# Order of the Vector engine's work inside the scan loop: the deferred gating and norm steps and the weight split placed relative to the y and state updates

A Trainium2 kernel in raw Bass, reviewed for correctness before it was run.

## The reference

~~~python
import math
import jax, jax.numpy as jnp
from jax import lax
import numpy as np
D_MODEL = 1024
BATCH = 1
SEQ = 512
DEPTH = 2
N_A_LAYERS = DEPTH // 2
N_B_LAYERS = DEPTH - N_A_LAYERS
EXPAND = 2
D_INNER = EXPAND * D_MODEL
SSM_HEAD_DIM = 64
SSM_HEADS = D_INNER // SSM_HEAD_DIM
SSM_GROUPS = 8
D_STATE = 128
CONV_K = 4
CHUNK = 128
CONV_DIM = D_INNER + 2 * SSM_GROUPS * D_STATE
IN_PROJ_DIM = D_INNER + CONV_DIM + SSM_HEADS
WINDOWS = (128, 512, 2048)
DILATIONS = (1, 4, 16)
N_ATTN_GROUPS = len(WINDOWS)
HEAD_DIM = 64
N_Q_HEADS = D_MODEL // HEAD_DIM
N_KV_HEADS = 4
Q_WIDTH = N_ATTN_GROUPS * N_Q_HEADS * HEAD_DIM
KV_WIDTH = N_ATTN_GROUPS * N_KV_HEADS * HEAD_DIM
O_WIDTH = N_Q_HEADS * HEAD_DIM
ATTN_BLOCK = 128
ATTN_SCALE = HEAD_DIM ** -0.5
MLP_HIDDEN = 4 * D_MODEL
NORM_EPS = 1e-6
GATED_NORM_EPS = 1e-5
kernel_name = "yoco_mamba2_dilated_attn_hybrid"
def rms_norm(x, eps=NORM_EPS):
    xf = x.astype(jnp.float32)
    return (xf * lax.rsqrt(jnp.mean(xf * xf, axis=-1, keepdims=True) + eps)).astype(x.dtype)
def ada_params(c, w, b, n):
    return jnp.split(jax.nn.silu(c) @ w + b, n, axis=-1)
def modulate(x, shift, scale):
    return rms_norm(x) * (1 + scale[:, None, :]) + shift[:, None, :]
def sq_relu_mlp(h, w1, w2):
    a = jax.nn.relu(h @ w1)
    return (a * a) @ w2
def causal_depthwise_conv(u, w, b):
    out = lax.conv_general_dilated(
        u, w[:, None, :], window_strides=(1,), padding=[(CONV_K - 1, 0)],
        dimension_numbers=('NWC', 'WIO', 'NWC'), feature_group_count=u.shape[-1])
    return out + b
def ssd_chunked(xh, dt, A, Bm, Cm):
    b, s, h, p = xh.shape
    g, n = Bm.shape[2], Bm.shape[3]
    r = h // g
    nc, l = s // CHUNK, CHUNK
    X = (xh.astype(jnp.float32) * dt[..., None]).reshape(b, nc, l, g, r, p)
    a_cs = jnp.cumsum((dt * A).reshape(b, nc, l, g, r), axis=2)
    Bc = Bm.astype(jnp.float32).reshape(b, nc, l, g, n)
    Cc = Cm.astype(jnp.float32).reshape(b, nc, l, g, n)
    causal = jnp.tril(jnp.ones((l, l), dtype=bool))[None, None, :, :, None, None]
    seg = a_cs[:, :, :, None] - a_cs[:, :, None, :]
    Lmat = jnp.exp(jnp.where(causal, seg, -jnp.inf))
    CB = jnp.einsum('bclgn,bcsgn->bclsg', Cc, Bc)
    y_diag = jnp.einsum('bclsg,bclsgr,bcsgrp->bclgrp', CB, Lmat, X)
    decay_to_end = jnp.exp(a_cs[:, :, -1:] - a_cs)
    chunk_states = jnp.einsum('bclgn,bclgr,bclgrp->bcgrpn', Bc, decay_to_end, X)
    chunk_decay = jnp.exp(a_cs[:, :, -1])
    def step(state, inp):
        st, dec = inp
        return state * dec[..., None, None] + st, state
    init = jnp.zeros((b, g, r, p, n), jnp.float32)
    _, prev_states = lax.scan(step, init, (jnp.moveaxis(chunk_states, 1, 0), jnp.moveaxis(chunk_decay, 1, 0)))
    prev_states = jnp.moveaxis(prev_states, 0, 1)
    y_off = jnp.einsum('bclgn,bcgrpn,bclgr->bclgrp', Cc, prev_states, jnp.exp(a_cs))
    return (y_diag + y_off).reshape(b, s, h, p)
def mamba2_mixer(h, w_in, conv_w, conv_b, dt_bias, A_log, D_skip, norm_w, w_out):
    b, s, _ = h.shape
    zxbcdt = h @ w_in
    z = zxbcdt[..., :D_INNER]
    xBC = zxbcdt[..., D_INNER:D_INNER + CONV_DIM]
    dt = zxbcdt[..., D_INNER + CONV_DIM:]
    xBC = jax.nn.silu(causal_depthwise_conv(xBC, conv_w, conv_b))
    xs = xBC[..., :D_INNER].reshape(b, s, SSM_HEADS, SSM_HEAD_DIM)
    Bm = xBC[..., D_INNER:D_INNER + SSM_GROUPS * D_STATE].reshape(b, s, SSM_GROUPS, D_STATE)
    Cm = xBC[..., D_INNER + SSM_GROUPS * D_STATE:].reshape(b, s, SSM_GROUPS, D_STATE)
    dt = jax.nn.softplus(dt.astype(jnp.float32) + dt_bias.astype(jnp.float32))
    A = -jnp.exp(A_log.astype(jnp.float32))
    y = ssd_chunked(xs, dt, A, Bm, Cm)
    y = y + D_skip.astype(jnp.float32)[:, None] * xs.astype(jnp.float32)
    y = y.reshape(b, s, D_INNER).astype(h.dtype) * jax.nn.silu(z)
    y = rms_norm(y.reshape(b, s, SSM_GROUPS, D_INNER // SSM_GROUPS), GATED_NORM_EPS).reshape(b, s, D_INNER)
    return (y * norm_w) @ w_out
def dilated_window_attention(q, k, v, dilation):
    b, s, hq, dh = q.shape
    hkv = k.shape[2]
    rep = hq // hkv
    L = s // dilation
    steps = (WINDOWS[DILATIONS.index(dilation)]) // dilation
    nb = -(-L // ATTN_BLOCK)
    Lp = nb * ATTN_BLOCK
    def to_residue(t):
        t = t.reshape(b, L, dilation, *t.shape[2:]).swapaxes(1, 2).reshape(b * dilation, L, *t.shape[2:])
        return jnp.pad(t, [(0, 0), (0, Lp - L)] + [(0, 0)] * (t.ndim - 2))
    qb = to_residue(q).reshape(-1, nb, ATTN_BLOCK, hkv, rep, dh)
    kb = to_residue(k).reshape(-1, nb, ATTN_BLOCK, hkv, dh)
    vb = to_residue(v).reshape(-1, nb, ATTN_BLOCK, hkv, dh)
    def with_prev(t):
        prev = jnp.pad(t, [(0, 0), (1, 0), (0, 0), (0, 0), (0, 0)])[:, :-1]
        return jnp.concatenate([prev, t], axis=2)
    k_ext, v_ext = with_prev(kb), with_prev(vb)
    scores = jnp.einsum('znqhrd,znkhd->znhrqk', qb, k_ext).astype(jnp.float32) * ATTN_SCALE
    qi = jnp.arange(ATTN_BLOCK)[:, None]
    kj = jnp.arange(2 * ATTN_BLOCK)[None, :]
    dist = ATTN_BLOCK + qi - kj
    key_pos = jnp.arange(nb)[:, None, None] * ATTN_BLOCK - ATTN_BLOCK + kj[None]
    mask = (dist >= 0)[None] & (dist <= steps)[None] & (key_pos >= 0)
    scores = jnp.where(mask[None, :, None, None], scores, -jnp.inf)
    m = jnp.max(scores, axis=-1, keepdims=True)
    pr = jnp.exp(scores - m)
    den = jnp.sum(pr, axis=-1, keepdims=True)
    lse = (m + jnp.log(den))[..., 0]
    out = jnp.einsum('znhrqk,znkhd->znqhrd', pr / den, v_ext.astype(jnp.float32))
    out = out.reshape(-1, Lp, hq, dh)[:, :L]
    lse = jnp.transpose(lse, (0, 1, 4, 2, 3)).reshape(-1, Lp, hq)[:, :L]
    def from_residue(t):
        return t.reshape(b, dilation, L, *t.shape[2:]).swapaxes(1, 2).reshape(b, s, *t.shape[2:])
    return from_residue(out), from_residue(lse)
def shared_kv(x, c, kv_ada_w, kv_ada_b, kv_w, k_norm):
    b, s, _ = x.shape
    shift, scale = ada_params(c, kv_ada_w, kv_ada_b, 2)
    kv = modulate(x, shift, scale) @ kv_w
    k = kv[..., :KV_WIDTH].reshape(b, s, N_ATTN_GROUPS, N_KV_HEADS, HEAD_DIM)
    v = kv[..., KV_WIDTH:].reshape(b, s, N_ATTN_GROUPS, N_KV_HEADS, HEAD_DIM)
    k = rms_norm(k) * k_norm[:, None, :]
    return k, v
def dilated_mixture_mixer(h, k_sh, v_sh, w_q, q_norm, w_o):
    b, s, _ = h.shape
    q = (h @ w_q).reshape(b, s, N_ATTN_GROUPS, N_Q_HEADS, HEAD_DIM)
    q = rms_norm(q) * q_norm[:, None, :]
    outs, lses = [], []
    for g in range(N_ATTN_GROUPS):
        o_g, l_g = dilated_window_attention(q[:, :, g], k_sh[:, :, g], v_sh[:, :, g], DILATIONS[g])
        outs.append(o_g)
        lses.append(l_g)
    w = jax.nn.softmax(jnp.stack(lses), axis=0)
    o = jnp.einsum('gbsh,gbshd->bshd', w, jnp.stack(outs))
    return o.reshape(b, s, O_WIDTH).astype(h.dtype) @ w_o
def setup_inputs(seed: int = 0) -> dict:
    key = jax.random.key(seed)
    ks = jax.random.split(key, 32)
    def nrm(k, shape, scale):
        return jax.random.normal(k, shape, jnp.float32) * scale
    NA, NB = N_A_LAYERS, N_B_LAYERS
    ada_scale = 0.5 * D_MODEL ** -0.5
    dt0 = jnp.exp(jax.random.uniform(ks[7], (NA, SSM_HEADS), jnp.float32, math.log(1e-3), math.log(1e-1)))
    return {
        'x': nrm(ks[0], (BATCH, SEQ, D_MODEL), 1.0),
        'c': nrm(ks[1], (BATCH, D_MODEL), 1.0),
        'a_ada_w': nrm(ks[2], (NA, D_MODEL, 6 * D_MODEL), ada_scale),
        'a_ada_b': nrm(ks[3], (NA, 6 * D_MODEL), 0.01),
        'a_w_in': nrm(ks[4], (NA, D_MODEL, IN_PROJ_DIM), D_MODEL ** -0.5),
        'a_conv_w': nrm(ks[5], (NA, CONV_K, CONV_DIM), CONV_K ** -0.5),
        'a_conv_b': nrm(ks[6], (NA, CONV_DIM), 0.01),
        'a_dt_bias': dt0 + jnp.log(-jnp.expm1(-dt0)),
        'a_A_log': jnp.log(jax.random.uniform(ks[8], (NA, SSM_HEADS), jnp.float32, 1.0, 16.0)),
        'a_D': 1.0 + nrm(ks[9], (NA, SSM_HEADS), 0.1),
        'a_norm_w': 1.0 + nrm(ks[10], (NA, D_INNER), 0.05),
        'a_w_out': nrm(ks[11], (NA, D_INNER, D_MODEL), D_INNER ** -0.5),
        'a_mlp_w1': nrm(ks[12], (NA, D_MODEL, MLP_HIDDEN), D_MODEL ** -0.5),
        'a_mlp_w2': nrm(ks[13], (NA, MLP_HIDDEN, D_MODEL), MLP_HIDDEN ** -0.5),
        'kv_ada_w': nrm(ks[14], (D_MODEL, 2 * D_MODEL), ada_scale),
        'kv_ada_b': nrm(ks[15], (2 * D_MODEL,), 0.01),
        'kv_w': nrm(ks[16], (D_MODEL, 2 * KV_WIDTH), D_MODEL ** -0.5),
        'k_norm': 1.0 + nrm(ks[17], (N_ATTN_GROUPS, HEAD_DIM), 0.05),
        'b_ada_w': nrm(ks[18], (NB, D_MODEL, 6 * D_MODEL), ada_scale),
        'b_ada_b': nrm(ks[19], (NB, 6 * D_MODEL), 0.01),
        'b_w_q': nrm(ks[20], (NB, D_MODEL, Q_WIDTH), D_MODEL ** -0.5),
        'b_q_norm': 1.0 + nrm(ks[21], (NB, N_ATTN_GROUPS, HEAD_DIM), 0.05),
        'b_w_o': nrm(ks[22], (NB, O_WIDTH, D_MODEL), O_WIDTH ** -0.5),
        'b_mlp_w1': nrm(ks[23], (NB, D_MODEL, MLP_HIDDEN), D_MODEL ** -0.5),
        'b_mlp_w2': nrm(ks[24], (NB, MLP_HIDDEN, D_MODEL), MLP_HIDDEN ** -0.5),
    }
def reference(x, c, a_ada_w, a_ada_b, a_w_in, a_conv_w, a_conv_b, a_dt_bias, a_A_log, a_D,
              a_norm_w, a_w_out, a_mlp_w1, a_mlp_w2, kv_ada_w, kv_ada_b, kv_w, k_norm,
              b_ada_w, b_ada_b, b_w_q, b_q_norm, b_w_o, b_mlp_w1, b_mlp_w2):
    k_sh, v_sh = None, None
    for layer in range(DEPTH):
        if layer < N_A_LAYERS:
            i = layer
            sh_m, sc_m, g_m, sh_f, sc_f, g_f = ada_params(c, a_ada_w[i], a_ada_b[i], 6)
            x = x + g_m[:, None, :] * mamba2_mixer(
                modulate(x, sh_m, sc_m), a_w_in[i], a_conv_w[i], a_conv_b[i], a_dt_bias[i],
                a_A_log[i], a_D[i], a_norm_w[i], a_w_out[i])
            x = x + g_f[:, None, :] * sq_relu_mlp(modulate(x, sh_f, sc_f), a_mlp_w1[i], a_mlp_w2[i])
            if layer == N_A_LAYERS - 1:
                k_sh, v_sh = shared_kv(x, c, kv_ada_w, kv_ada_b, kv_w, k_norm)
        else:
            j = layer - N_A_LAYERS
            sh_m, sc_m, g_m, sh_f, sc_f, g_f = ada_params(c, b_ada_w[j], b_ada_b[j], 6)
            x = x + g_m[:, None, :] * dilated_mixture_mixer(
                modulate(x, sh_m, sc_m), k_sh, v_sh, b_w_q[j], b_q_norm[j], b_w_o[j])
            x = x + g_f[:, None, :] * sq_relu_mlp(modulate(x, sh_f, sc_f), b_mlp_w1[j], b_mlp_w2[j])
    return x
_drawn_inputs = setup_inputs
def setup_inputs(seed=0):
    import zlib
    import numpy as np
    out = dict(_drawn_inputs(seed))
    spreads = {}
    factors = {'a_ada_b': 3.154,
     'a_conv_b': 8.0,
     'a_D': 3.491,
     'a_norm_w': 3.877,
     'kv_ada_b': 8.0,
     'k_norm': 8.0,
     'b_ada_b': 4.148,
     'b_q_norm': 8.0}
    for name, (base, spread) in spreads.items():
        noise = np.random.default_rng([zlib.crc32(name.encode()), seed]).standard_normal(out[name].shape)
        drawn = base * np.exp(spread * noise) if base else spread * noise
        out[name] = __import__('jax').numpy.asarray(drawn.astype(out[name].dtype))
    for name, factor in factors.items():
        out[name] = (out[name] * factor).astype(out[name].dtype)
    return out
~~~

## The kernel before

This version passed the check below.

Parts that the change does not touch are left out, as marked.

~~~python
import concourse.bass as bass
from concourse import mybir
from contextlib import ExitStack
F32 = mybir.dt.float32
F32R = mybir.dt.float32r
ALU = mybir.AluOpType
ACT = mybir.ActivationFunctionType
AX = mybir.AxisListType
P = 128
D = 1024
KT = D // P
S = 512
DI = 2 * D
GROUPS = 8
HEADS = 32
HPG = HEADS // GROUPS
NCH = 4
L = S // NCH
HD = 64
TAPS = 4
HID = 4 * D
NG = 3
QH = 16
KVH = 4
REP = QH // KVH
DIL = (1, 4, 16)
NEG = -1.0e30
EPS = 1e-6
GEPS = 1e-5
SLOTS = 4
CW = 256
UNROLL = 4
# ... lines 33 to 58 left out
def trunk(nc, ins, out, stop=None):
    ctx = ExitStack()
    with ctx:
# ... lines 62 to 71 left out
        def pb(name, shape):
            return ctx.enter_context(nc.psum_tensor(name, shape, F32))
        def sem(name):
            return ctx.enter_context(nc.semaphore(name))
# ... lines 76 to 91 left out
        LAST = prev.m0 + prev.chunks
# ... lines 93 to 122 left out
        ADA = {"x": (ada_a, 1, 16), "bc": (ada_a, 2, 32), "m1a": (ada_kv, 0, 96), "m2a": (ada_b, 0, 48),
               "m1b": (ada_b, 1, 64), "m2b": (ada_b, 2, 80)}
        SH_M, SC_M, G_M, SH_F, SC_F, G_F = range(0, 48, 8)
# ... lines 126 to 151 left out
        MISC = cursor[0]
# ... lines 153 to 185 left out
        cs_dram = nc.dram_tensor("cs_dram", (NCH, GROUPS, HPG, L), F32, kind="Internal").ap()
# ... lines 187 to 203 left out
        PS = [pb(f"PS{n}", [P, S]) for n in range(8)]
        BANK = PS[0:4]
        NB, MB = PS[4], PS[5]
# ... lines 207 to 223 left out
        NORM_OF = {"init": 0, "out": 1, "m2b": 2, "o": 3}
        HID0 = {"m1a": 0, "m1b": 16, "n1a": 32, "n1b": 48}
        CREDIT = {"hid_ready": 2, "mt_ready": 2, "yps_ready": 2, "y_out": 1, "y_ready": 1, "z_ready": 3,
                  "groot_ready": 2, "cb_ready": 1, "cs_ready": 1, "state_ready": 1, "conv_sum": 3, "relu_ready": 3,
                  "masked": 2, "pt_ps": 2, "pt0_ready": 2, "pt1_ready": 1, "pv_ready": 5, "o_kept": 2, "stat_kept": 1}
        POOL_IN, ROWS_IN = 16 * 4, 16 * 11
        CONV0 = {"x": 0, "bc": 16}
        block = ctx.enter_context(nc.Block())
        END = {"A0": "bc", "A1": "out", "A2": "m2b"}.get(stop)
        ACTIVE = []
# ... lines 234 to 237 left out
        NEXT = dict(zip(ACTIVE, ACTIVE[1:]))
# ... lines 239 to 262 left out
            spread(0, 0)
            spread(1, 0)
            pool.wait_ge(s_["conv_ready"], 4 * GROUPS)
            def group(g):
                for c in range(NCH):
                    it = NCH * g + c
                    pool.wait_ge(ab_in[c % 2], 32 * g + 16 * (c // 2 + 1))
                    wait(pool, "mt_ready", it - 1)
                    pool.tensor_tensor(seg[:, c % 2], ab[:, c % 2],
                                       negm[:, :].unsqueeze(1).broadcast_to([P, HPG, L]), ALU.add).then_inc(s_["seg_ready"], 1)
                    if c:
                        n = (NCH - 1) * g + c
                        pool.wait_ge(s_["ecs_ready"], n)
                        wait(pool, "yps_ready", it - 1)
                        pool.tensor_tensor(c_dec[:, c % 2], ab[:, c % 2],
                                           conv[:, 4 * g + 3, c * L:(c + 1) * L].unsqueeze(1).broadcast_to([P, HPG, L]),
                                           ALU.mult).then_inc(s_["cs_ready"], 1)
                        wait(pool, "cs_ready", n)
                    else:
                        pool.wait_ge(s_["seg_ready"], it + 1)
                    if c < 2:
                        spread(c + 2, g)
                    elif not (isinstance(g, int) and g == GROUPS - 1):
                        spread(c - 2, g + 1)
            with pool.Fori(0, GROUPS - 1) as g:
                group(g)
            group(GROUPS - 1)
        def conv_tile(name, i, u, t):
            if name == "x":
                return 2 * UNROLL * i + 2 * u + t, 4 * UNROLL * i + 4 * u + t
            return 2 * GROUPS + 2 * UNROLL * i + 2 * u + t, i + 4 * (2 * u + t) + 2
        def step_sizes_act(act):
            wait(act, "dt_ps", 1)
            wait(act, "pool_in", POOL_IN)
            nc.scalar.activation(dt_T[:, :], PS[6][0:HEADS, :], ACT.Identity, bias=dt_bias[:, 0:1]).then_inc(s_["dt_T_ready"], 1)
            nc.scalar.activation(a_exp[:, :], a_exp[:, :], ACT.Exp).then_inc(s_["aexp_ready"], 1)
            wait(act, "e_in", 1)
            nc.scalar.activation(sp_e[:, :], sp_p[:, :], ACT.Exp, scale=-1.0).then_inc(s_["e_ready"], 1)
            wait(act, "dec_in", 1)
            nc.scalar.activation(sp_e[:, :], sp_z[:, :], ACT.Exp).then_inc(s_["dec_ready"], 1)
            nc.scalar.activation(dtab[:, 3].rearrange("p c g h -> p (c g h)"), sp_zz[:, :], ACT.Exp).then_inc(s_["dec_ready"], 1)
        def step_sizes_vec(v, own):
            flat = dtab[:, :, :, :, :].rearrange("p k c g h -> p k (c g h)")
            v.wait_ge(s_["pool_in"], POOL_IN)
            own.mark(nc.vector.memset(dtw_hi[:, :, :].bitcast(F32), 0.0))
            own.link(nc.vector.memset(dtw_lo[:, :, :].bitcast(F32), 0.0))
            own.link(nc.vector.tensor_copy(dtw_hi[:, :, 0:HEADS], dt_w[:, :, :]))
            nc.vector.tensor_tensor(dtw_lo[:, :, 0:HEADS], dt_w[:, :, :], dtw_hi[:, :, 0:HEADS].bitcast(F32),
                                    ALU.subtract).then_inc(s_["dtw_ready"], 1)
            v.wait_ge(s_["dt_t"], 1)
            own.link(nc.vector.tensor_copy(sp_v[:, :], PS[7][:, 0:P]))
            nc.vector.scalar_tensor_tensor(out=sp_p[:, :], in0=sp_v[:, :], scalar=-1.0, in1=sp_v[:, :],
                                           op0=ALU.mult, op1=ALU.max).then_inc(s_["e_in"], 1)
            v.wait_ge(s_["e_ready"], 1)
            own.link(nc.vector.tensor_scalar(sp_z[:, :], sp_e[:, :], 2.0, None, ALU.add))
            own.link(nc.vector.reciprocal(sp_z[:, :], sp_z[:, :]))
            own.link(nc.vector.tensor_tensor(sp_z[:, :], sp_z[:, :], sp_e[:, :], ALU.mult))
            own.link(nc.vector.tensor_tensor(sp_zz[:, :], sp_z[:, :], sp_z[:, :], ALU.mult))
            own.link(nc.vector.tensor_scalar(sp_p[:, :], sp_zz[:, :], 1.0 / 15, None, ALU.mult))
            for n in (13, 11, 9, 7, 5, 3):
                own.link(nc.vector.scalar_tensor_tensor(out=sp_p[:, :], in0=sp_p[:, :], scalar=1.0 / n, in1=sp_zz[:, :],
                                                        op0=ALU.add, op1=ALU.mult))
            own.link(nc.vector.scalar_tensor_tensor(out=sp_p[:, :], in0=sp_p[:, :], scalar=1.0, in1=sp_z[:, :],
                                                    op0=ALU.add, op1=ALU.mult))
            own.link(nc.vector.tensor_scalar(sp_v[:, :], sp_v[:, :], 0.0, None, ALU.max))
            own.link(nc.vector.scalar_tensor_tensor(out=flat[:, 0], in0=sp_p[:, :], scalar=2.0, in1=sp_v[:, :],
                                                    op0=ALU.mult, op1=ALU.add))
            v.wait_ge(s_["aexp_ready"], 1)
            nc.vector.scalar_tensor_tensor(out=dt_a[:, :].rearrange("p (c h) -> p c h", c=NCH),
                                           in0=flat[:, 0].rearrange("p (c h) -> p c h", c=NCH), scalar=-1.0,
                                           in1=a_exp[:, :].unsqueeze(1).broadcast_to([P, NCH, HEADS]),
                                           op0=ALU.mult, op1=ALU.mult).then_inc(s_["dtA_ready"], 1)
            v.wait_ge(s_["cum_ready"], 1)
            nc.vector.tensor_copy(sp_v[:, :], PS[7][:, P:2 * P]).then_inc(s_["cs_sb"], 1)
            own.link(nc.vector.tensor_scalar(flat[:, 1], PS[7][:, P:2 * P], -1.0, None, ALU.mult))
            own.link(nc.vector.tensor_copy(sp_zz[:, :], PS[7][:, 2 * P:3 * P]))
            nc.vector.tensor_tensor(sp_z[:, :], sp_zz[:, :], flat[:, 1], ALU.add).then_inc(s_["dec_in"], 1)
            v.wait_ge(s_["cs_tt"], 1)
            nc.vector.tensor_copy(cs_T[:, :], PS[6][:, 0:P]).then_inc(s_["cs_T_ready"], 1)
            v.wait_ge(s_["d_ps"], 1)
            own.link(nc.vector.tensor_copy(dcol[:, :, 0], MB[:, 0:2 * GROUPS]))
            v.wait_ge(s_["dec_ready"], 2)
            nc.vector.tensor_tensor(flat[:, 2], flat[:, 0], sp_e[:, :], ALU.mult).then_inc(s_["dtab_ready"], 1)
        def step_sizes_pe(pe):
            pe.wait_ge(s_["dtw_ready"], 1)
            pe.wait_ge(s_["pool_in"], POOL_IN)
            for k in range(KT):
                for w, x in ((dtw_hi, h_hi), (dtw_hi, h_lo), (dtw_lo, h_hi)):
                    last = nc.tensor.matmul(PS[6][:, :], w[:, k], x[:, k], start=(k == 0 and w is dtw_hi and x is h_hi),
                                            stop=(k == KT - 1 and w is dtw_lo))
            last.then_inc(s_["dt_ps"], 1)
            pe.wait_ge(s_["dt_T_ready"], 1)
            for c in range(NCH):
                last = nc.tensor.transpose(PS[7][:, c * HEADS:(c + 1) * HEADS], dt_T[:, c * L:(c + 1) * L], ident[0:HEADS, 0:HEADS])
            last.then_inc(s_["dt_t"], 1)
            pe.wait_ge(s_["dtA_ready"], 1)
            nc.tensor.matmul(PS[7][:, P:2 * P], tri[:, :], dt_a[:, :], start=True, stop=True)
            nc.tensor.matmul(PS[7][:, 2 * P:3 * P], ones[:, :], dt_a[:, :], start=True, stop=True).then_inc(s_["cum_ready"], 1)
            pe.wait_ge(s_["cs_sb"], 1)
            nc.tensor.transpose(PS[6][:, 0:P], sp_v[:, :], ident[:, :]).then_inc(s_["cs_tt"], 1)
            nc.tensor.matmul(MB[:, 0:2 * GROUPS], half[:, :], d_row[:, :], start=True, stop=True).then_inc(s_["d_ps"], 1)
        def lag_act(act, g, gp, c):
            if c == 0:
                for t in range(2):
                    wait(act, "yz_ready", 2 * g + t + 1)
                    nc.scalar.activation(g_sq[:, t], conv[:, 4 * g + t], ACT.Square).then_inc(s_["gsq_ready"], 1)
            if c == 1:
                wait(act, "gms_ready", g + 1)
                nc.scalar.activation(g_sq[:, 1], BANK[2 * gp][:, :], ACT.Ln, bias=GEPS, scale=1.0 / CW).then_inc(s_["groot_ready"], 1)
                wait(act, "groot_ready", g + 1)
                nc.scalar.activation(g_sq[:, 0], g_sq[:, 1], ACT.Exp, scale=-0.5).then_inc(s_["grstd_ready"], 1)
            if c == 2:
                for t in range(2):
                    wait(act, "gmod_ready", 2 * g + t + 1)
                    nc.scalar.activation(big[:, 4 * g + 2 + t], z_act[:, t], ACT.Copy).then_inc(s_["y_hi"], 1)
        def steps_of(units):
            steps = [(u, c) for u in range(units) for c in range(NCH)]
            return list(zip(steps, steps[1:] + [None]))
        def scan_act(act, split_next):
            def body(i, units):
                def decays(u, c):
                    g, gp = UNROLL * i + u, u % 2
                    wait(act, "stg_ready", g + 1)
                    wait(act, "seg_ready", NCH * g + c + 1)
                    for hh in range(HPG):
                        last = nc.scalar.activation(seg[:, c % 2, hh], seg[:, c % 2, hh], ACT.Exp, bias=gcol[:, gp, 1, c, hh])
                    last.then_inc(s_["lm_ready"], 1)
                    if c:
                        nc.scalar.activation(ab[:, c % 2], ab[:, c % 2], ACT.Exp).then_inc(s_["ecs_ready"], 1)
                decays(0, 0)
                for (u, c), after in steps_of(units):
                    g, gp = UNROLL * i + u, u % 2
                    if after:
                        decays(*after)
                    if c == 0:
                        split_next("z", i, u)
                    if u:
                        lag_act(act, g - 1, 1 - gp, c)
                    if c == NCH - 1:
                        wait(act, "chunk_used", st["z"].m0 + g + 1)
                        wait(act, "y_out", 2 * g)
                        for t in range(2):
                            nc.scalar.activation(z_act[:, t], BANK[2 * gp + t][:, :], ACT.Silu).then_inc(s_["z_ready"], 1)
                for c in range(NCH):
                    lag_act(act, UNROLL * i + UNROLL - 1, 1, c)
            bodies(act, "z", body)
        def lag_vec(v, g, gp, c):
            if c == 0:
                wait(v, "y_ready", NCH * g + NCH)
                for t in range(2):
                    wait(v, "z_ready", 2 * g + t + 1)
                    nc.vector.tensor_tensor(conv[:, 4 * g + t], conv[:, 4 * g + t], z_act[:, t], ALU.mult).then_inc(s_["yz_ready"], 1)
            if c == 1:
                v.wait_ge(s_["gsq_ready"], 2 * g + 2)
                nc.vector.tensor_tensor(g_sq[:, 0], g_sq[:, 0], g_sq[:, 1], ALU.add).then_inc(s_["gsum_ready"], 1)
            if c == 2:
                v.wait_ge(s_["grstd_ready"], g + 1)
                for t in range(2):
                    nc.vector.scalar_tensor_tensor(out=z_act[:, t], in0=conv[:, 4 * g + t], scalar=vec2[:, 32 + 2 * g + t],
                                                   in1=g_sq[:, 0], op0=ALU.mult, op1=ALU.mult).then_inc(s_["gmod_ready"], 1)
            if c == 3:
                for t in range(2):
                    v.wait_ge(s_["y_hi"], 2 * g + t + 1)
                    nc.vector.tensor_tensor(big[:, 4 * g + t], z_act[:, t], big[:, 4 * g + 2 + t].bitcast(F32),
                                            ALU.subtract).then_inc(s_["y_out"], 1)
        def scan_vec(v, own, split_lo_next):
            v.wait_ge(s_["conv_ready"], 4 * GROUPS)
            v.wait_ge(s_["dtab_ready"], 1)
            conv_g = conv[:, :, :].rearrange("p (g f) s -> p g f s", f=4)
            def col(gp, kind, c, n):
                return gcol[:, gp, kind, c].broadcast_to([P, HPG, n])
            def body(i, units):
                def stage_group(u):
                    g = UNROLL * i + u
                    wait(v, "cb_ready", NCH * g)
                    own.mark(nc.vector.tensor_copy(gcol[:, u % 2, :, :, :, 0], dtab[:, :, :, g]))
                    nc.vector.tensor_copy(stg[:, :, :], conv_g[:, g]).then_inc(s_["stg_ready"], 1)
                    own.wait()
                def operands(u, c):
                    it = NCH * (UNROLL * i + u) + c
                    tb, cp, gp = PS[4 + c % 2], c % 2, u % 2
                    x_tok = tb[:, 0:CW].rearrange("p (h d) -> p h d", h=HPG)
                    wait(v, "cb_ready", it + 1)
                    last = nc.vector.tensor_tensor(x_dt[:, cp], x_tok, col(gp, 0, c, HD), ALU.mult)
                    if c < NCH - 1:
                        nc.vector.tensor_tensor(x_end[:, cp], x_tok, col(gp, 2, c, HD), ALU.mult)
                        last = nc.vector.tensor_copy(b_tok[:, cp], tb[:, CW:CW + P])
                    last.then_inc(s_["xdt_ready"], 1)
                    v.wait_ge(s_["lm_ready"], it + 1)
                    nc.vector.tensor_tensor(m_t[:, cp], tb[:, 3 * P:4 * P].unsqueeze(1).broadcast_to([P, HPG, L]),
                                            seg[:, cp], ALU.mult).then_inc(s_["mt_ready"], 1)
                stage_group(0)
                operands(0, 0)
                for (u, c), after in steps_of(units):
                    g, gp = UNROLL * i + u, u % 2
                    it = NCH * g + c
                    if after:
                        if after[1] == 0:
                            stage_group(u + 1)
                        operands(*after)
                    if c == 0:
                        split_lo_next("z", i, u)
                    if u:
                        lag_vec(v, g - 1, 1 - gp, c)
                    wait(v, "yps_ready", it + 1)
                    for j in range(2):
                        y_t = conv[:, 4 * g + j, c * L:(c + 1) * L]
                        last = nc.vector.scalar_tensor_tensor(out=y_t, in0=y_t, scalar=dcol[:, 2 * g + j],
                                                              in1=PS[6][:, j * L:(j + 1) * L], op0=ALU.mult, op1=ALU.add)
                    last.then_inc(s_["y_ready"], 1)
                    if c < NCH - 1:
                        new = PS[7][:, 0:CW].rearrange("p (h d) -> p h d", h=HPG)
                        if c:
                            own.link(nc.vector.tensor_tensor(s_dec[:, :, :], state[:, :, :], col(gp, 3, c, HD), ALU.mult))
                            v.wait_ge(s_["st_ready"], (NCH - 1) * g + c + 1)
                            last = nc.vector.tensor_tensor(state[:, :, :], s_dec[:, :, :], new, ALU.add)
                        else:
                            v.wait_ge(s_["st_ready"], (NCH - 1) * g + c + 1)
                            last = nc.vector.tensor_copy(state[:, :, :], new)
                        last.then_inc(s_["state_ready"], 1)
                        wait(v, "state_ready", (NCH - 1) * g + c + 1)
                for c in range(NCH):
                    lag_vec(v, UNROLL * i + UNROLL - 1, 1, c)
            n = st["z"].chunks // UNROLL
            with v.Fori(0, n) as i:
                own.enter(i, 3 * UNROLL)
                body(i, UNROLL)
            own.leave(n)
        def scan_pe(pe, products):
            wait(pe, "conv_sum", 4 * GROUPS)
            def group_sum(g, gp):
                pe.wait_ge(s_["gsum_ready"], g + 1)
                wait(pe, "z_ready", 2 * g + 2)
                nc.tensor.matmul(BANK[2 * gp][:, :], ones[:, :], g_sq[:, 0], start=True, stop=True).then_inc(s_["gms_ready"], 1)
            def body(i, units):
                def by_tokens(u, c):
                    g = UNROLL * i + u
                    tb, sl = PS[4 + c % 2], slice(c * L, (c + 1) * L)
                    pe.wait_ge(s_["stg_ready"], g + 1)
                    wait(pe, "mt_ready", NCH * g + c - 1)
                    for j in range(3 if c < NCH - 1 else 2):
                        nc.tensor.transpose(tb[:, j * P:(j + 1) * P], stg[:, j, sl], ident[:, :])
                    nc.tensor.matmul(tb[:, 3 * P:4 * P], stg[:, 2, sl], stg[:, 3, sl], start=True, stop=True).then_inc(s_["cb_ready"], 1)
                by_tokens(0, 0)
                for (u, c), after in steps_of(units):
                    g, gp = UNROLL * i + u, u % 2
                    it, cp = NCH * g + c, c % 2
                    if after:
                        by_tokens(*after)
                    if c == 0:
                        wait(pe, "z_ready", 2 * g - 2)
                        wait(pe, "groot_ready", g - 1)
                    last = products("z", i, u, range(2 * c, 2 * c + 2))
                    if c == NCH - 1:
                        last.then_inc(s_["chunk_used"], 1)
                    if c == 1 and u:
                        group_sum(g - 1, 1 - gp)
                    pe.wait_ge(s_["xdt_ready"], it + 1)
                    wait(pe, "mt_ready", it + 1)
                    wait(pe, "y_ready", it)
                    if c:
                        wait(pe, "cs_ready", (NCH - 1) * g + c)
                        wait(pe, "state_ready", (NCH - 1) * g + c)
                    for hh in range(HPG):
                        dst = PS[6][HD * (hh % 2):HD * (hh % 2) + HD, (hh // 2) * L:(hh // 2 + 1) * L]
                        last = nc.tensor.matmul(dst, x_dt[:, cp, hh], m_t[:, cp, hh], start=True, stop=(c == 0))
                        if c:
                            last = nc.tensor.matmul(dst, state[:, hh], c_dec[:, cp, hh], start=False, stop=True)
                    last.then_inc(s_["yps_ready"], 1)
                    if c < NCH - 1:
                        wait(pe, "state_ready", (NCH - 1) * g + c)
                        nc.tensor.matmul(PS[7][:, 0:CW], b_tok[:, cp], x_end[:, cp].rearrange("p h d -> p (h d)"),
                                         start=True, stop=True).then_inc(s_["st_ready"], 1)
                group_sum(UNROLL * i + UNROLL - 1, 1)
            bodies(pe, "z", body)
        KV_END, Q_END = st["kv"].m0 + st["kv"].chunks, st["q"].m0 + st["q"].chunks
        K_TILES = NG * KVH // 2
        UNITS = NG * KVH
        BLOCKS = S // P
        BODY = 2 * BLOCKS
        q_all, _ = sb("q_all", [P, NG * QH // 2, S], at=AT_BIG)
        k_all, _ = sb("k_all", [P, K_TILES, S], at=AT_BIG + 4 * S * NG * QH // 2)
        o_sqk, o_vp = at(o_acc, [2, S], [2, S])
        qk_s, _ = sb("qk_s", [P, 2, S], at=o_sqk)
        v_order, _ = sb("v_order", [P, 2, S], at=o_vp)
        (o_vt,) = at(o_r + 4 * 2 * S, [NG, BLOCKS, KVH * HD])
        v_all, _ = sb("v_all", [P, NG, BLOCKS, KVH * HD], at=o_vt)
        o_mk, o_mr, o_bd = at(o_vt + 4 * NG * BLOCKS * KVH * HD, [2, P], [P], [P])
        win_mask, _ = sb("win_mask", [P, 2, P], at=o_mk)
        res_mask, _ = sb("res_mask", [P, P], at=o_mr)
        head_ones, _ = sb("head_ones", [P, P], at=o_bd)
        head_row, _ = sb("head_row", [QH, QH // 2, P], at=o_r)
        o_qs, o_ks, o_vs, o_sm, o_pt = at(AT_H, [2, 2, S], [2, S], [2, BLOCKS, HD], [2, REP, 2 * P], [2, 2, S])
        q_u, _ = sb("q_u", [P, 2, 2, S], at=o_qs)
        k_u, _ = sb("k_u", [P, 2, S], at=o_ks)
        v_u, _ = sb("v_u", [P, 2, BLOCKS, HD], at=o_vs)
        probs, _ = sb("probs", [P, 2, REP, 2 * P], at=o_sm)
        probs_t, _ = sb("probs_t", [P, 2, 2, REP, P], at=o_pt)
        o_b1, o_b2, o_b3, o_b4 = at(o_acc, [2, 2, BLOCKS, REP], [2, BLOCKS, REP], [NG, BLOCKS, KVH, REP], [NG, BLOCKS, KVH, REP])
        stat, _ = sb("stat", [P, 2, 2, BLOCKS, REP], at=o_b1)
        neg_max, _ = sb("neg_max", [P, 2, BLOCKS, REP, 1], at=o_b2)
        max_all, _ = sb("max_all", [P, NG, BLOCKS, KVH, REP], at=o_b3)
        sum_all, _ = sb("sum_all", [P, NG, BLOCKS, KVH, REP], at=o_b4)
        o_c1, o_c2, o_c3 = at(AT_BIG + 4 * S * NG * QH // 2, [NG, S], [NG, S], [S])
        w_t, _ = sb("w_t", [QH, NG, S], at=o_c1)
        sum_t, _ = sb("sum_t", [QH, NG, S], at=o_c2)
        top, _ = sb("top", [QH, S], at=o_c3)
        mix_a, _ = sb("mix_a", [P, 2, S], at=o_sqk)
        mix_b, _ = sb("mix_b", [P, 2, S], at=o_vp)
        def by_residue(ap, g):
            return ap.rearrange("p (i r) -> p r i", r=DIL[g])
        def in_residues(ap, g):
            return ap.rearrange("p (r i) -> p r i", r=DIL[g])
        def attention_masks(pool):
            own = s_["masks_ready"]
            wait(pool, "hid_ready", 2 * st["m1a"].chunks + 2 * st["m1b"].chunks)
            wait(pool, "ada_tab", 7)
            pool.memset(win_mask[:, 1], 0.0).then_inc(own, 1)
            pool.memset(head_ones[:, :], 1.0).then_inc(own, 1)
            pool.memset(head_row[:, :, :], 1.0).then_inc(own, 1)
            pool.tensor_copy(win_mask[:, 0], negm[:, :]).then_inc(own, 1)
            pool.wait_ge(own, 4)
            pool.affine_select(out=win_mask[:, 1], in_=win_mask[:, 1], compare_op=ALU.is_ge, fill=NEG, base=0,
                               pattern=[[-1, P]], channel_multiplier=1).then_inc(own, 1)
            pool.affine_select(out=head_ones[:, :], in_=head_ones[:, :], compare_op=ALU.is_ge, fill=0.0, base=0,
                               pattern=[[-HD, 2], [0, HD]], channel_multiplier=1).then_inc(own, 1)
            pool.affine_select(out=head_row[:, :, :], in_=head_row[:, :, :], compare_op=ALU.is_ge, fill=0.0, base=0,
                               pattern=[[P, QH // 2], [1, P]], channel_multiplier=-HD).then_inc(own, 1)
            pool.wait_ge(own, 7)
            pool.affine_select(out=res_mask[:, :], in_=win_mask[:, 1], compare_op=ALU.is_ge, fill=NEG, base=S // DIL[2] - 1,
                               pattern=[[S // DIL[2], P * DIL[2] // S], [0, S // DIL[2]]], channel_multiplier=-1).then_inc(own, 1)
            pool.affine_select(out=head_ones[:, :], in_=head_ones[:, :], compare_op=ALU.is_ge, fill=0.0, base=HD - 1,
                               pattern=[[HD, 2], [0, HD]], channel_multiplier=-1).then_inc(own, 1)
            pool.affine_select(out=head_row[:, :, :], in_=head_row[:, :, :], compare_op=ALU.is_ge, fill=0.0, base=HD - 1,
                               pattern=[[-P, QH // 2], [-1, P]], channel_multiplier=HD).then_inc(own, 1)
        def attention_pool(pool):
            pool.wait_ge(s_["chunk_used"], Q_END)
            pool.wait_ge(s_["qk_done"], K_TILES + NG * QH // 2)
            pool.wait_ge(s_["v_tok"], K_TILES)
            for g in range(NG):
                with pool.Fori(0, KVH // 2) as i:
                    for u in range(2):
                        wait(pool, "pv_ready", BLOCKS * (KVH * g + 2 * i + u - 1))
                        for j in range(2):
                            pool.tensor_copy(in_residues(q_u[:, u, j], g),
                                             by_residue(q_all[:, KT * g + 4 * i + 2 * u + j], g)).then_inc(s_["q_staged"], 1)
                        wait(pool, "q_staged", 2 * (KVH * g + 2 * i + u) + 2)
                        for side in range(2):
                            pool.tensor_copy(k_u[side * HD:(side + 1) * HD, u],
                                             k_all[u * HD:(u + 1) * HD, 2 * g + i]).then_inc(s_["half_staged"], 1)
                            wait(pool, "half_staged", 2 * (KVH * g + 2 * i + u) + side + 1)
                        pool.tensor_copy(v_u[:, u], v_all[:, g, :, :].rearrange("p b (i h d) -> p b i h d", i=2, h=2)[:, :, i, u]).then_inc(s_["staged"], 1)
        def norm_act(act, done, scale, bias):
            for t in range(2):
                wait(act, "qk_sum", done + t + 1)
                nc.scalar.activation(qk_s[:, t], PS[6 + t][:, :], ACT.Ln, bias=bias, scale=scale).then_inc(s_["qk_root"], 1)
            for t in range(2):
                wait(act, "qk_root", done + t + 1)
                nc.scalar.activation(qk_s[:, t], qk_s[:, t], ACT.Exp, scale=-0.5).then_inc(s_["qk_rstd"], 1)
        def norm_vec(v, done, pair, cols_, dests):
            for t in range(2):
                v.wait_ge(s_["qk_rstd"], done + t + 1)
                dst, src, rs = dests(t), BANK[2 * pair + t][:, :], qk_s[:, t]
                if len(dst.shape) == 3:
                    src, rs = by_residue(src, cols_[1]), by_residue(rs, cols_[1])
                nc.vector.scalar_tensor_tensor(out=dst, in0=src, scalar=vec2[:, cols_[0]], in1=rs,
                                               op0=ALU.mult, op1=ALU.mult).then_inc(s_["qk_done"], 1)
        def sums_pe(pe, done, first=False):
            for t in range(2):
                pe.wait_ge(s_["qk_sq"], done + t + 1)
                if not first:
                    pe.wait_ge(s_["qk_root"], done + t - 1)
                nc.tensor.matmul(PS[6 + t][:, :], head_ones[:, :], qk_s[:, t], start=True, stop=True).then_inc(s_["qk_sum"], 1)
        def blocks_of(g):
            return [(n, n // BLOCKS, n % BLOCKS, 2 if g == 0 and n % BLOCKS else 1) for n in range(BODY)]
        def attention_act(act, name, split_next, norm, residual_chunk):
            if name == "kv":
                norm(2, 2, st["m1b"].m0 + st["m1b"].chunks, 4, KV_SH)
                wait(act, "ada_tab", 7)
                for j in range(st["kv"].chunks):
                    i, u = divmod(j, UNROLL)
                    split_next("kv", i, u)
                    if 0 < j <= K_TILES // 2:
                        norm_act(act, 2 * (j - 1), 1.0 / HD, EPS)
                    if j == st["kv"].chunks - 1:
                        norm(None, 3, None, 5, B0 + SH_M)
                    m = st["kv"].m0 + j
                    wait(act, "chunk_used", m + 1)
                    for t in range(2):
                        bank = BANK[2 * (j % 2) + t][:, :]
                        if j < K_TILES // 2:
                            if j:
                                wait(act, "qk_done", 2 * j - 1 + t)
                            nc.scalar.activation(qk_s[:, t], bank, ACT.Square).then_inc(s_["qk_sq"], 1)
                        else:
                            n = 2 * j - K_TILES + t
                            if n >= 2:
                                wait(act, "v_tt", n - 1)
                            g = n // 2
                            nc.scalar.activation(in_residues(v_order[:, t], g), by_residue(bank, g), ACT.Copy).then_inc(s_["v_perm"], 1)
            elif name == "q":
                with act.Fori(0, NG) as i:
                    for u in range(UNROLL):
                        c = UNROLL * i + u
                        split_next("q", i, u)
                        if u:
                            norm_act(act, K_TILES + 2 * (c - 1), 1.0, HD * EPS)
                        wait(act, "chunk_used", st["q"].m0 + c + 1)
                        for t in range(2):
                            wait(act, "qk_done", K_TILES + 2 * c - 1 + t)
                            nc.scalar.activation(qk_s[:, t], BANK[2 * (u % 2) + t][:, :], ACT.Square).then_inc(s_["qk_sq"], 1)
                    norm_act(act, K_TILES + 2 * (UNROLL * i + UNROLL - 1), 1.0, HD * EPS)
            else:
                wait(act, "qk_done", K_TILES + NG * QH // 2)
                for g in range(NG):
                    with act.Fori(0, 2) as i:
                        base = BODY * (2 * g + i)
                        blocks = blocks_of(g)
                        wait(act, "stat_kept", 2 * g + i)
                        for step in range(BODY + 1):
                            if step < BODY:
                                n, u, b, nk = blocks[step]
# ... lines 685 to 1393 left out
_INS = ["x", "c", "a_ada_w", "a_ada_b", "a_w_in", "a_conv_w", "a_conv_b", "a_dt_bias", "a_A_log", "a_D",
        "a_norm_w", "a_w_out", "a_mlp_w1", "a_mlp_w2", "kv_ada_w", "kv_ada_b", "kv_w", "k_norm",
        "b_ada_w", "b_ada_b", "b_w_q", "b_q_norm", "b_w_o", "b_mlp_w1", "b_mlp_w2"]
def kernel(**inputs):
# ... lines 1398 to 1402 left out
    for name in _INS:
        a = np.ascontiguousarray(inputs[name])
        arrays["in_" + name] = a
        aps[name] = nc.dram_tensor("in_" + name, a.shape, mybir.dt.from_np(a.dtype), kind="ExternalInput").ap()
    out = nc.dram_tensor("out_x", (1, S, D), F32, kind="ExternalOutput").ap()
# ... lines 1408 to 1411 left out
~~~

## The change

In each chunk step of the SSD scan, the Vector engine should finish the latency-critical work first: add the scan output in PS[6] into `conv`, then update the recurrent `state`. The lagging work of the previous group (`lag_vec`) and the low-part weight split for the next chunk (`split_lo_next`) follow it, so they no longer delay the release of PS[6] and the state that TensorE and the next chunk wait for. The instructions and their increments are the same as before, in a different order on one queue.

~~~diff
--- before.py
+++ after.py
@@ -459,12 +459,8 @@
                     if after:
                         if after[1] == 0:
                             stage_group(u + 1)
                         operands(*after)
-                    if c == 0:
-                        split_lo_next("z", i, u)
-                    if u:
-                        lag_vec(v, g - 1, 1 - gp, c)
                     wait(v, "yps_ready", it + 1)
                     for j in range(2):
                         y_t = conv[:, 4 * g + j, c * L:(c + 1) * L]
                         last = nc.vector.scalar_tensor_tensor(out=y_t, in0=y_t, scalar=dcol[:, 2 * g + j],
@@ -480,8 +476,12 @@
                             v.wait_ge(s_["st_ready"], (NCH - 1) * g + c + 1)
                             last = nc.vector.tensor_copy(state[:, :, :], new)
                         last.then_inc(s_["state_ready"], 1)
                         wait(v, "state_ready", (NCH - 1) * g + c + 1)
+                    if c == 0:
+                        split_lo_next("z", i, u)
+                    if u:
+                        lag_vec(v, g - 1, 1 - gp, c)
                 for c in range(NCH):
                     lag_vec(v, UNROLL * i + UNROLL - 1, 1, c)
             n = st["z"].chunks // UNROLL
             with v.Fori(0, n) as i:
~~~

## The check

The check is the build for the chip, then a run in the instruction-level simulator with its race detector on. The run must end, and the outputs must be finite and agree with the reference within bounds. The ways it can end:

A. it passes
B. a data race: two accesses to the same memory (SBUF, PSUM or DRAM) that nothing orders, a PSUM bank conflict among them
C. a semaphore race: a wait that different increments can meet, or an increment or clear that is not ordered with a wait and can change what the wait sees
D. deadlock or hang: instructions wait on each other for ever, whether the build finds the cycle, the simulator stops, or the run times out
E. NaN or inf turns up in an output or on the way
F. wrong values: finite, but they differ from the reference by more than the check allows
G. a read of memory that was never written or still holds another tile's data, or an access out of bounds
H. the build refuses the kernel: no space, an operand or instruction that the hardware rules do not allow, or a check of the builder such as low-precision accumulation
I. the chip stops the program with an error

## The review, before the run

The change only reorders one engine's in-order queue. The risk is therefore a wait that now stands in front of the increment another engine needs in order to satisfy it.

**Vector against TensorE, at c = 1 (least trust).** In `scan_pe`, each step runs `by_tokens` for the next step, then `products`. At `if c == 1 and u:` it runs `group_sum(g - 1, 1 - gp)`. Only after that come the y matmuls, ending in `last.then_inc(s_["yps_ready"], 1)`.
- `group_sum` opens with `pe.wait_ge(s_["gsum_ready"], g + 1)`. Called with g-1, it needs `gsum_ready` >= g.
- `gsum_ready` has one producer in the scan: the `c == 1` branch of `lag_vec`, once per group.
- After the change, `lag_vec(v, g - 1, 1 - gp, c)` stands behind `wait(v, "yps_ready", it + 1)` of the same step.

With numbers, at g = 1, u = 1, c = 1, it = 5:
- Vector issues `operands(1,2)`, then waits for the sixth `yps_ready`.
- TensorE has given five (it = 0..4). Before the sixth it waits for `gsum_ready` >= 1.
- `gsum_ready` is 0, because `lag_vec(v, 0, 0, 1)` is next on Vector, behind the yps wait.
- ScalarE passes `decays(1,2)` and then waits in `lag_act` c = 1 on `gms_ready` 1, which is `group_sum`'s own increment. It cannot break the cycle.
- GpSimd stalls in turn on `mt_ready` and `yps_ready`.

`CREDIT` has `"yps_ready": 2` but no entry for `gsum_ready`. The credits appear to shift both the initial count and the wait target, keeping early targets positive; even `it - 1` and `2 * g - 2` become at least 1. They cannot stand in for a y product, since Vector reads PS[6] right after the wait. The old order had no cycle: `lag_vec` c = 1 needed only `gsq_ready`, which ScalarE gives from c = 0 work, so it ran before the yps wait.

**Does anything stop earlier?**
- u = 0, c = 0..3: no `lag_vec` and no `group_sum`. `operands` runs one step ahead, so `xdt_ready` it+1 and `mt_ready` it+1 are met before TensorE needs them.
- `split_lo_next("z", i, u)` prepares the following chunk, by its name. It now follows the y step of c = 0, still three steps before TensorE needs that chunk.
- u = 1, c = 0 (it = 4): TensorE waits `z_ready` 0 and `groot_ready` 0 plus credits. No `group_sum` runs, so `yps_ready` 5 arrives. Vector then runs `lag_vec` c = 0 and gives `yz_ready`; ScalarE squares and gives `gsq_ready` 2. Everything reaches step (1,1).

**Memory order.**
- `conv[:, 4*g+t]` of the previous group: y writes are covered by `wait(v, "y_ready", NCH * g + NCH)` in `lag_vec`. The current group's y tiles are disjoint.
- `z_act`: ScalarE's writes wait on `y_out` 2g, and Vector's reads wait on `z_ready`. Unchanged.
- `g_sq`: passed through `gsq_ready`, `gsum_ready`, `gms_ready` and `grstd_ready`. Unchanged.
- PS[6] and PS[7]: guarded by `yps_ready`/`y_ready` and `st_ready`/`state_ready`. Unchanged.
- BANK[2·gp]: `group_sum` waits `z_ready` 2g+2 before overwriting the bank. Unchanged.

**Counts.** `own.enter(i, 3 * UNROLL)` expects 12. There are 4 marks from `stage_group` and 8 links and none in the moved calls that are visible. Every semaphore receives the same total per trip.

**Shapes, dtypes, numerics, space.** No operand changes, so a builder refusal over rules or a numeric difference is unlikely.

The four-wait chain is closed entirely by visible lines. It occurs on the first trip of the loop, at the second group.

A 2%, B 2%, C 1%, D 93%, E 0.5%, F 0.5%, G 0.5%, H 0.5%, I 0%.

Forecast: D

## The result

The version deadlocked.

~~~text
DeadlockException: Deadlock detected!
simulate(): machine quiescent with 5 timeline(s) still parked — deadlock:
  core 0 I-10351: parked on SemWait { wait: SyncWait { sync_type: semaphore, id: 172, ant_name: Some("gsum_ready"), wait_mode: sem_ge_reg, wait_value: None, wait_reg: Some("PE_tmp_10117") }, receive_overhead_ns: 12 }
  core 0 I-1108: parked on SemWait { wait: SyncWait { sync_type: semaphore, id: 162, ant_name: Some("ecs_ready"), wait_mode: sem_ge_reg, wait_value: None, wait_reg: Some("Pool_tmp_1089") }, receive_overhead_ns: 8 }
  core 0 I-15032: parked on SemWait { wait: SyncWait { sync_type: semaphore, id: 165, ant_name: Some("yps_ready"), wait_mode: sem_ge_reg, wait_value: None, wait_reg: Some("DVE_tmp_6033") }, receive_overhead_ns: 11 }
  core 0 I-2353: parked on SemWait { wait: SyncWait { sync_type: semaphore, id: 173, ant_name: Some("gms_ready"), wait_mode: sem_ge_reg, wait_value: None, wait_reg: Some("Activation_tmp_2223") }, receive_overhead_ns: 4 }
  core 0 I-298: parked on SemWait { wait: SyncWait { sync_type: semaphore, id: 120, ant_name: Some("chunk_used"), wait_mode: sem_ge_imm, wait_value: Some(18), wait_reg: None }, receive_overhead_ns: 0 }
  Core 0: PE waits for DVE, DVE waits for PE.
  The program has branches, so an instruction said to be still to come may never run.
  Core 0: PE is stuck at I-10351 (RegisterAlu, just before kernel.py:496): gsum_ready (Sem172) is 0 and must be >= 1. DVE I-6068 (TensorTensor, kernel.py:417) would add 1, but comes 10 instructions after I-15032, where DVE is stuck; 3 more instructions would add to it.
  Core 0: DVE is stuck at I-15032 (FusedRegOps, just before kernel.py:466): yps_ready (Sem165) is 7 and must be >= 8. PE I-10166 (Matmult, kernel.py:528) adds 1 on each pass of its loop, and PE is stuck in that loop at I-10351; 15 more instructions would add to it.
  Core 0: SP is stuck at I-298 (DMACopy, kernel.py:964): chunk_used (Sem120) is 17 and must be >= 18. PE I-10269 (Matmult, kernel.py:1309) adds 1 on each pass of its loop, and PE is stuck in that loop at I-10351; 53 more instructions would add to it.
  Core 0: PL is stuck at I-1108 (EventSemaphore, just before kernel.py:277): ecs_ready (Sem162) is 5 and must be >= 6. ACT I-2247 (Activation, kernel.py:391) adds 1 on each pass of its loop, and ACT is stuck in that loop at I-2353; 11 more instructions would add to it.
[cut]
~~~

## The repair

A later version passed the same check. Against the failing version:

~~~diff
--- before.py
+++ after.py
@@ -356,28 +356,28 @@
                 last = nc.tensor.transpose(PS[7][:, c * HEADS:(c + 1) * HEADS], dt_T[:, c * L:(c + 1) * L], ident[0:HEADS, 0:HEADS])
             last.then_inc(s_["dt_t"], 1)
             pe.wait_ge(s_["dtA_ready"], 1)
             nc.tensor.matmul(PS[7][:, P:2 * P], tri[:, :], dt_a[:, :], start=True, stop=True)
             nc.tensor.matmul(PS[7][:, 2 * P:3 * P], ones[:, :], dt_a[:, :], start=True, stop=True).then_inc(s_["cum_ready"], 1)
             pe.wait_ge(s_["cs_sb"], 1)
             nc.tensor.transpose(PS[6][:, 0:P], sp_v[:, :], ident[:, :]).then_inc(s_["cs_tt"], 1)
             nc.tensor.matmul(MB[:, 0:2 * GROUPS], half[:, :], d_row[:, :], start=True, stop=True).then_inc(s_["d_ps"], 1)
         def lag_act(act, g, gp, c):
-            if c == 0:
+            if c == 1:
                 for t in range(2):
                     wait(act, "yz_ready", 2 * g + t + 1)
                     nc.scalar.activation(g_sq[:, t], conv[:, 4 * g + t], ACT.Square).then_inc(s_["gsq_ready"], 1)
-            if c == 1:
+            if c == 2:
                 wait(act, "gms_ready", g + 1)
                 nc.scalar.activation(g_sq[:, 1], BANK[2 * gp][:, :], ACT.Ln, bias=GEPS, scale=1.0 / CW).then_inc(s_["groot_ready"], 1)
                 wait(act, "groot_ready", g + 1)
                 nc.scalar.activation(g_sq[:, 0], g_sq[:, 1], ACT.Exp, scale=-0.5).then_inc(s_["grstd_ready"], 1)
-            if c == 2:
+            if c == 3:
                 for t in range(2):
                     wait(act, "gmod_ready", 2 * g + t + 1)
                     nc.scalar.activation(big[:, 4 * g + 2 + t], z_act[:, t], ACT.Copy).then_inc(s_["y_hi"], 1)
         def steps_of(units):
             steps = [(u, c) for u in range(units) for c in range(NCH)]
             return list(zip(steps, steps[1:] + [None]))
         def scan_act(act, split_next):
             def body(i, units):
                 def decays(u, c):
@@ -409,28 +409,28 @@
         def lag_vec(v, g, gp, c):
             if c == 0:
                 wait(v, "y_ready", NCH * g + NCH)
                 for t in range(2):
                     wait(v, "z_ready", 2 * g + t + 1)
                     nc.vector.tensor_tensor(conv[:, 4 * g + t], conv[:, 4 * g + t], z_act[:, t], ALU.mult).then_inc(s_["yz_ready"], 1)
             if c == 1:
                 v.wait_ge(s_["gsq_ready"], 2 * g + 2)
                 nc.vector.tensor_tensor(g_sq[:, 0], g_sq[:, 0], g_sq[:, 1], ALU.add).then_inc(s_["gsum_ready"], 1)
-            if c == 2:
-                v.wait_ge(s_["grstd_ready"], g + 1)
-                for t in range(2):
-                    nc.vector.scalar_tensor_tensor(out=z_act[:, t], in0=conv[:, 4 * g + t], scalar=vec2[:, 32 + 2 * g + t],
-                                                   in1=g_sq[:, 0], op0=ALU.mult, op1=ALU.mult).then_inc(s_["gmod_ready"], 1)
             if c == 3:
                 for t in range(2):
                     v.wait_ge(s_["y_hi"], 2 * g + t + 1)
                     nc.vector.tensor_tensor(big[:, 4 * g + t], z_act[:, t], big[:, 4 * g + 2 + t].bitcast(F32),
                                             ALU.subtract).then_inc(s_["y_out"], 1)
+        def scale_vec(v, g):
+            v.wait_ge(s_["grstd_ready"], g + 1)
+            for t in range(2):
+                nc.vector.scalar_tensor_tensor(out=z_act[:, t], in0=conv[:, 4 * g + t], scalar=vec2[:, 32 + 2 * g + t],
+                                               in1=g_sq[:, 0], op0=ALU.mult, op1=ALU.mult).then_inc(s_["gmod_ready"], 1)
         def scan_vec(v, own, split_lo_next):
             v.wait_ge(s_["conv_ready"], 4 * GROUPS)
             v.wait_ge(s_["dtab_ready"], 1)
             conv_g = conv[:, :, :].rearrange("p (g f) s -> p g f s", f=4)
             def col(gp, kind, c, n):
                 return gcol[:, gp, kind, c].broadcast_to([P, HPG, n])
             def body(i, units):
                 def stage_group(u):
                     g = UNROLL * i + u
@@ -454,18 +454,20 @@
                 stage_group(0)
                 operands(0, 0)
                 for (u, c), after in steps_of(units):
                     g, gp = UNROLL * i + u, u % 2
                     it = NCH * g + c
                     if after:
                         if after[1] == 0:
                             stage_group(u + 1)
                         operands(*after)
+                    if c == NCH - 1 and u:
+                        scale_vec(v, g - 1)
                     wait(v, "yps_ready", it + 1)
                     for j in range(2):
                         y_t = conv[:, 4 * g + j, c * L:(c + 1) * L]
                         last = nc.vector.scalar_tensor_tensor(out=y_t, in0=y_t, scalar=dcol[:, 2 * g + j],
                                                               in1=PS[6][:, j * L:(j + 1) * L], op0=ALU.mult, op1=ALU.add)
                     last.then_inc(s_["y_ready"], 1)
                     if c < NCH - 1:
                         new = PS[7][:, 0:CW].rearrange("p (h d) -> p h d", h=HPG)
                         if c:
@@ -476,18 +478,20 @@
                             v.wait_ge(s_["st_ready"], (NCH - 1) * g + c + 1)
                             last = nc.vector.tensor_copy(state[:, :, :], new)
                         last.then_inc(s_["state_ready"], 1)
                         wait(v, "state_ready", (NCH - 1) * g + c + 1)
                     if c == 0:
                         split_lo_next("z", i, u)
                     if u:
                         lag_vec(v, g - 1, 1 - gp, c)
                 for c in range(NCH):
+                    if c == NCH - 1:
+                        scale_vec(v, UNROLL * i + UNROLL - 1)
                     lag_vec(v, UNROLL * i + UNROLL - 1, 1, c)
             n = st["z"].chunks // UNROLL
             with v.Fori(0, n) as i:
                 own.enter(i, 3 * UNROLL)
                 body(i, UNROLL)
             own.leave(n)
         def scan_pe(pe, products):
             wait(pe, "conv_sum", 4 * GROUPS)
             def group_sum(g, gp):
@@ -509,19 +513,19 @@
                     it, cp = NCH * g + c, c % 2
                     if after:
                         by_tokens(*after)
                     if c == 0:
                         wait(pe, "z_ready", 2 * g - 2)
                         wait(pe, "groot_ready", g - 1)
                     last = products("z", i, u, range(2 * c, 2 * c + 2))
                     if c == NCH - 1:
                         last.then_inc(s_["chunk_used"], 1)
-                    if c == 1 and u:
+                    if c == 2 and u:
                         group_sum(g - 1, 1 - gp)
                     pe.wait_ge(s_["xdt_ready"], it + 1)
                     wait(pe, "mt_ready", it + 1)
                     wait(pe, "y_ready", it)
                     if c:
                         wait(pe, "cs_ready", (NCH - 1) * g + c)
                         wait(pe, "state_ready", (NCH - 1) * g + c)
                     for hh in range(HPG):
                         dst = PS[6][HD * (hh % 2):HD * (hh % 2) + HD, (hh // 2) * L:(hh // 2 + 1) * L]
~~~

## Which parts matter

Each of these was run through the same check:

- the repair without its part at lines 365 to 365 (from `if c == 0:`) of the failing version: passed the check
- the repair without its part at lines 369 to 369 (from `if c == 1:`) of the failing version: passed the check
- the repair without its part at lines 374 to 422 (from `if c == 2:`) of the failing version: failed with a data race ("RaceCondition: Single-core race (core 0) / READ(z_act_103) without proper synchronization with prior op WRITE(z_act_103) which is DVE instruction #273, but this READ is only synchronized with DVE instructions through #268. / Prior Instruction I-6145 : DVE TensorScalarPtr wait:S[grstd_ready]>=R[DVE_tmp_5929] out=[dt.float32@z_act_103_set:[[1024, 128], [1, 512]]] in=[dt.float32@conv_52_set:R[DVE_tmp_5832][[16384, 128], [1, 512]], dt.float32@vec2_64_set:R[DVE_tmp_6105][[54, 128], [1, 1]], dt.float32@g_sq_105_set:[[1024, 128], [1, 512]]] op0=AluOpType.mult r")
- only the part of the repair at lines 365 to 365 (from `if c == 0:`) of the failing version: deadlocked, as before
- only the part of the repair at lines 369 to 369 (from `if c == 1:`) of the failing version: deadlocked, as before
- only the part of the repair at lines 374 to 422 (from `if c == 2:`) of the failing version: deadlocked, as before

## Why

**The fault.** The change puts `lag_vec(v, g - 1, 1 - gp, c)` behind `wait(v, "yps_ready", it + 1)` in the same Vector step. TensorE still ran `group_sum(g - 1, 1 - gp)` under `if c == 1 and u:`, ahead of the y matmuls that end in `last.then_inc(s_["yps_ready"], 1)`.

The order on each queue at step u = 1, c = 1 of the first trip (g = 1, it = 5):
- TensorE: `products`, then `group_sum(0, 0)`, whose first line is `pe.wait_ge(s_["gsum_ready"], g + 1)` with target 1, then the matmuls that give `yps_ready`.
- Vector: `operands(1, 2)`, then the `yps_ready` wait, then the y and state updates, then `lag_vec` c = 1, which holds the only visible increment of `gsum_ready`.

TensorE therefore waits for an increment that stands later on Vector's queue, and Vector for one that stands later on TensorE's. For u = 0 there is neither a `group_sum` nor a `lag_vec` in the step, so the first group runs through.

**The message fits this count.** `CREDIT` holds `"yps_ready": 2`. Five y products (it = 0 to 4) plus 2 give 7, and the target 6 plus 2 gives 8: "yps_ready (Sem165) is 7 and must be >= 8". `gsum_ready` is 0 against 1.

The other three engines only follow:
- ScalarE has passed `decays(1, 2)` and waits on `gms_ready`, which `group_sum` gives.
- GpSimd needs `ecs_ready` 6 and has 5 (three from g = 0, two from g = 1). The sixth comes from `decays(1, 3)`, behind ScalarE's wait.
- SP waits on `chunk_used`.

**What removes it.** By the code, it is TensorE's `if c == 2 and u:`. TensorE now gives the c = 1 y product without needing `gsum_ready`. Vector then runs `lag_vec` c = 1 at the end of that step, and TensorE meets `group_sum` one step later. The producer comes first in a real order, so this is a cure.

**What the part runs decide.**
- The shifts at lines 365 and 369 (the squares to c = 1, the Ln and Exp to c = 2) are not needed when taken out one at a time: the repair passes without the one and without the other, and each alone still deadlocks. Leaving out both together was not run. They move ScalarE's waits later, to match the new positions; any gain in time is not shown.
- The part at lines 374 to 422 moves the `y_hi` copies to c = 3 and deletes the scaling from `lag_vec`. Alone it deadlocks. Without it, `scale_vec` and the old c = 2 branch both run. Vector then writes the scaled `z_act` twice per group and `gmod_ready` gets four increments where the waits count two. The `y_hi` waits in `lag_vec` c = 3 can then be met by copies of the first write, so nothing orders Vector's own read of `z_act` there after the second write. The report fits this, though the reading instruction is not shown: #268 and #273 are five apart, as are the `stg` copy of `stage_group` and the first write of `scale_vec` in step (1,3). This part is thus a companion of `scale_vec`.
- In that race run a `z_act` write after `grstd_ready` appears. That write needs `gms_ready`, hence `gsum_ready`, so the run got past the original cycle. The cure lies in what remained, which agrees with the `group_sum` line.

**Not settled.** The `group_sum` line alone, without `scale_vec` and the ScalarE shifts, was not run. Traced through steps (1,1) to (1,3), it appears to be enough. `scale_vec` was not tested separately either. Undoing the change is known to pass, since that is the version before.

## On a chip

Yes: the program would hang there too, because Vector's queue is in order, TensorE's matmuls start in program order, and each engine waits on a semaphore increment that stands behind the other's wait. This rests on the code and on the Trainium skill's "Debugging Trainium Hangs", which names an unsatisfiable set of semaphore waits as a cause of hangs; no chip run is shown.

## The review in hindsight

The forecast was right, and so was the place: step (1,1), it = 5, in the first trip. The deciding step was to write TensorE's order (`group_sum`, then the y matmuls) beside Vector's new order (the `yps_ready` wait, then `lag_vec` c = 1) and to find that `gsum_ready` has a single producer. The reading of the credits also holds: the tool's 7 and 8 are the review's 5 and 6 plus the 2 in `CREDIT`.

There are two small flaws. The review says "GpSimd stalls in turn on `mt_ready` and `yps_ready`", but the tool shows it at `ecs_ready`, 5 of 6. By the code, `mt_ready` has 7 plus 2 credits against a target of 6 plus 2, so that wait passes. The sixth `ecs_ready` comes from `decays(1, 3)`, which stands behind ScalarE's `lag_act` wait. Counting GpSimd through it = 7 would have shown this.

"The four-wait chain" also overstates the cycle. It has two waits, TensorE's and Vector's; the other engines hang off it.

## What to carry to other kernels

When work is moved past a wait on an in-order engine, list each increment inside the moved block and find the wait it feeds on every other engine. If that wait stands ahead of the increment that the passed wait needs, and no earlier increment or credit meets either wait, the two engines form a cycle, even though the totals per trip are unchanged. Check a step in which all the conditional work is active: here the first group ran clean because both `group_sum` and `lag_vec` need u > 0. When a stage is moved into a new helper, delete it at the old place, since the run that kept both ended in a data race.
